# A change to a kernel

A Trainium2 kernel in raw Bass. Each change is traced through the code before it is run; then its result is given, and at the end why.

## The inputs

From the reference program:

~~~python
D_MODEL = 1024
BATCH = 1
SEQ = 512
DEPTH = 2
CHUNK = 64
N_MIXERS = 2
N_A = (DEPTH + 1) // 2
N_B = DEPTH // 2
D_RNN = D_MODEL
RG_BLOCKS = 4
RG_BW = D_RNN // RG_BLOCKS
CONV_W = 4
RG_C = 8.0
SB_HEADS = 16
SB_HEAD_DIM = D_MODEL // SB_HEADS
Q_BLOCK = 128
D_FF = int(math.ceil(8 * D_MODEL / 3 / 256) * 256)
RMS_EPS = 1e-6
GRID_W = 64
HEAD_DIM = 64
BLOCK = 128
A_HEADS = 8
A_KV = 2
B_HEADS = 8
B_KV = 2
WINDOW = 128
C_HEADS = 16
NA_ROWS = 8
NA_COLS = 16
MEM_LEN = 256
M_HEADS = 4
M_HEAD_DIM = 128
MEM_W = M_HEADS * M_HEAD_DIM
REL_BUCKETS = 32
REL_MAX_DIST = 128
ROPE_THETA = 10000.0
EPS = 1e-6
MIX_EVEN = A_HEADS * HEAD_DIM + B_HEADS * HEAD_DIM + MEM_W
MIX_ODD = C_HEADS * HEAD_DIM + MEM_W
SPLIT_EVEN = [A_HEADS * HEAD_DIM, A_KV * HEAD_DIM, A_KV * HEAD_DIM,
              B_HEADS * HEAD_DIM, B_KV * HEAD_DIM, B_KV * HEAD_DIM,
              MEM_W, MIX_EVEN]
IN_EVEN = sum(SPLIT_EVEN)
IN_ODD = sum(SPLIT_ODD)
N_EVEN = (DEPTH + 1) // 2
def setup_inputs(seed=0):
    out = dict(first_inputs(seed))
    for name, value in second_inputs(seed + 1).items():
        if name != "x":
            out[name + "_2"] = value
    return out
def setup_inputs(seed=0):
    import zlib
    import numpy as np
    out = dict(_drawn_inputs(seed))
    spreads = {}
    factors = {'norm_mix_g': 3.058,
     'norm_ffn_g': 2.798,
     'a_b_r': 8.0,
     'a_b_i': 8.0,
     'final_g': 2.829,
     'norm_gain_2': 5.211,
     'mem_norm_gain_2': 8.0,
     'q_norm_a_2': 8.0,
     'k_norm_a_2': 8.0,
     'sink_b_2': 8.0,
     'rel_bias_2': 3.503}
    for name, (base, spread) in spreads.items():
        noise = np.random.default_rng([zlib.crc32(name.encode()), seed]).standard_normal(out[name].shape)
        drawn = base * np.exp(spread * noise) if base else spread * noise
        out[name] = __import__('jax').numpy.asarray(drawn.astype(out[name].dtype))
    for name, factor in factors.items():
        out[name] = (out[name] * factor).astype(out[name].dtype)
    return out
~~~

## The kernel

This version passes the check below. Parts that the changes do not touch are left out, as marked.

~~~python
import math
from contextlib import ExitStack
import numpy as np
import concourse.bass as bass
from concourse import mybir
ACT = mybir.ActivationFunctionType
ALU = mybir.AluOpType
AX = mybir.AxisListType
F32 = mybir.dt.float32
F32R = mybir.dt.float32r
P = 128
S = 512
D = 1024
KD = D // P
# ... lines 15 to 49 left out
def wait(eng, sem, value):
    if not isinstance(value, int) or value > 0:
        eng.wait_ge(sem, value)
STICK, GQA, WIN, MEMA, NBR = "stick", "gqa", "win", "mem", "nbr"
# ... lines 54 to 66 left out
NORMS = {n: i for i, n in enumerate(("mem", "mix0", "ffn0", "mix1", "ffn1", "final", "even", "odd", "final2"))}
SQUARES = {n: 8 * (i if i < NORMS["even"] else i - 1) for n, i in NORMS.items()}
# ... lines 69 to 94 left out
def program(nc, a):
    with ExitStack() as ctx:
        def sb(name, shape, dt=F32):
            return ctx.enter_context(nc.sbuf_tensor(name, shape, dt))
        def sem(name):
            return ctx.enter_context(nc.semaphore(name))
        def dram(name, shape):
            return nc.dram_tensor(name, shape, F32, kind="Internal").ap()
        X = sb("X", [P, KD, S])
# ... lines 104 to 112 left out
        ones = sb("ones", [P, P])
        sq = sb("sq", [P, 2, S])
        acc = sb("acc", [P, S])
        rstd = sb("rstd", [P, S])
        warm = sb("warm", [P, 1])
        root_col = sb("root_col", [P, 2, 8])
        gs = sb("gs", [P, 2 * S + 4])
        rt = sb("rt", [P, S])
# ... lines 121 to 143 left out
        PT = part(6144, 2, 4 * S)
# ... lines 145 to 147 left out
        beta = [scr[:, 10240:11264], sq.rearrange("p a b -> p (a b)")]
# ... lines 149 to 152 left out
        Em = [[Em0[:, 0, :], Em0[:, 1, :]], [sq.rearrange("p a b -> p (a b)")[:, 0:8 * 112],
# ... lines 154 to 157 left out
        yt, xr, rf = acc, gx, rm
        ring = [QT[:, 0, :], QT[:, 1, :], sq[:, 0, :], sq[:, 1, :]]
# ... lines 160 to 162 left out
        ps = [ctx.enter_context(nc.psum_tensor(f"ps{i}", [P, S], F32)) for i in range(2)]
        sc, tr = (ctx.enter_context(nc.psum_tensor(n, [P, 2, S], F32)) for n in ("sc", "tr"))
# ... lines 165 to 168 left out
        w_in = [sem("w_in0"), sem("w_in1")]
        w_hi, w_lo = sem("w_hi"), sem("w_lo")
        w_used = sem("w_used")
        taken = sem("taken")
        mem_in, v_in, k_in = [sem("mem_in0"), sem("mem_in1")], sem("v_in"), sem("k_in")
        x_in = [sem(f"x_in{m}") for m in range(KD)]
        c_in, rope_in, rel_in = sem("c_in"), sem("rope_in"), sem("rel_in")
        sq_ok, acc_ok = sem("sq_ok"), sem("acc_ok")
        ms_ok, std_ok, rc_ok, rs_ok, bc_ok = (sem(n) for n in ("ms_ok", "std_ok", "rc_ok", "rs_ok", "bc_ok"))
        sg_ok, sg2_ok, acc2_ok = sem("sg_ok"), sem("sg2_ok"), sem("acc2_ok")
        prod_ok = sem("prod_ok")
        hh_ok, h_ok, r_ok = sem("hh_ok"), sem("h_ok"), sem("r_ok")
        xr_ok, gfe_ok, th_ok = sem("xr_ok"), sem("gfe_ok"), sem("th_ok")
        s_gate, gs_ok, qs_ok = sem("s_gate"), sem("gs_ok"), sem("qs_ok")
        x_ok, xf_ok = sem("x_ok"), sem("xf_ok")
        s_silu, s_prod = sem("s_silu"), sem("s_prod")
        yh_ok, y_ok = sem("yh_ok"), sem("y_ok")
        lam_e, lam_ok, dv = sem("lam_e"), sem("lam_ok"), sem("dv")
        xe_ok, ge_ok, xc_ok, ri_mm = sem("xe_ok"), sem("ge_ok"), sem("xc_ok"), sem("ri_mm")
        ri_ok, at_ok, m2_ok, mult_ok = sem("ri_ok"), sem("at_ok"), sem("m2_ok"), sem("mult_ok")
        yr_ok, wri_in, a_ok, pad_ok = sem("yr_ok"), sem("wri_in"), sem("a_ok"), sem("pad_ok")
        t_s, t_nm, t_e, t_p, t_t, t_pt = (sem(n) for n in ("t_s", "t_nm", "t_e", "t_p", "t_t", "t_pt"))
        t_in, t_nr = sem("t_in"), sem("t_nr")
        t_av = sem("t_av")
        v_tp, v_ok = sem("v_tp"), sem("v_ok")
        sb_ok, yt_ok = sem("sb_ok"), sem("yt_ok")
        one_ok = sem("one_ok")
        qa_ms, qa_std, qa_rc, qa_rs, qa_bc, qa_qn, qa_sw, qa_t, q_ok, k_ok = (
            sem(n) for n in ("qa_ms", "qa_std", "qa_rc", "qa_rs", "qa_bc", "qa_qn", "qa_sw", "qa_t", "q_ok", "k_ok"))
        ka_own, kb_ok, rf_ok, ns_ok = sem("ka_own"), sem("kb_ok"), sem("rf_ok"), sem("ns_ok")
        rel_mm, rel_ok, rel_st = sem("rel_mm"), sem("rel_ok"), sem("rel_st")
        ew_in, en_in = [sem("ew_in0"), sem("ew_in1")], [sem("en_in0"), sem("en_in1")]
# ... lines 201 to 206 stand in the diff
        @block.sync
        def _(sp):
            def load(u, slot, src):
                wait(sp, w_lo, u - 1)
                sp.dma_start(Wr[:, slot, 0:src.shape[1]], src).then_inc(w_in[slot], 16)
            sp.dma_start(vec[:, :], a["vec"]).then_inc(v_in, 16)
            for pos, row in enumerate(HEAD):
                load(pos, pos % 2, a["w8"][row])
                if pos < 2:
                    ms = slice(4 * pos, 4 * pos + 4)
                    sp.dma_start(memX[:, ms, :], a["mem"][:, ms, :]).then_inc(mem_in[pos], 16)
                if 3 <= pos < 11:
                    sp.dma_start(X[:, pos - 3, :], a["x"][:, pos - 3, :]).then_inc(x_in[pos - 3], 16)
            row0 = {}
            for name, kc, n in STREAM:
# ... lines 222 to 225 left out
                if name == "even_in":
                    for j in range(n):
                        load(u0 + j, j % 2, w[row + EVEN_ROWS[j]])
                    continue
# ... lines 230 to 237 stand in the diff
        def _(pool):
            for dst, src in ((ident[:, :], "ident"), (ones[:, :], "ones")):
                pool.dma_start(dst, a[src]).then_inc(c_in, 16)
            pool.wait_ge(mem_in[1], 16)
# ... lines 242 to 255 left out
            for i in range(12):
                m = i - 3
                if 1 <= m < KD:
                    pool.wait_ge(sq_ok, SQUARES["mix0"] + m + 1)
                    pool.wait_ge(acc_ok, SQUARES["mix0"] + m)
                    pool.tensor_tensor(acc[:, :], acc[:, :], sq[:, m % 2, :], ALU.add).then_inc(acc_ok, 1)
# ... lines 262 to 295 left out
            def mask_bias(i, hp, par):
# ... lines 297 to 300 left out
                for lo, hi, off in ((16, 48, 0), (0, 48, 32), (0, 32, 80)):
                    w = hi - lo
                    n = w // 16
                    pool.tensor_tensor(Em[par][hp][:, 8 * off:8 * (off + w)].rearrange("p (n k c) -> p n k c", n=n, k=8),
                                       e3[:, :, lo:hi].rearrange("p k (n c) -> p n k c", n=n),
                                       nmask[:, off:off + w].rearrange("p (n c) -> p n c", n=n).unsqueeze(2)
                                       .to_broadcast([P, n, 8, 16]), ALU.add).then_inc(em_ok, 1)
# ... lines 308 to 316 left out
            for hp in range(2):
                mask_bias(0, hp, 0)
            pool.wait_ge(acc_ok, SQUARES["odd"] + KD)
            with pool.Fori(0, 3) as it:
                next_bias(2 * it + 1, 1)
# ... lines 322 to 327 stand in the diff
                hi, lo = Wh[:, slot, k * P:(k + 1) * P], Wl[:, slot, k * P:(k + 1) * P]
                pe.matmul(bank[:, 0:n], hi, rh[:, k, :], start=(k == 0), stop=False)
                pe.matmul(bank[:, 0:n], hi, rl[:, k, :], start=False, stop=False)
                return pe.matmul(bank[:, 0:n], lo, rh[:, k, :], start=False, stop=(k == kc - 1))
            def unit(u, slot, bank, kc=KD, rh=Hh, rl=Hl, n=S, ready=None, after=None):
                pe.wait_ge(w_lo, u + 1)
                for k in range(kc):
                    if ready:
                        pe.wait_ge(ready[0], ready[1] + k + 1)
                    mm = products(slot, bank, k, kc, rh, rl, n)
                    if k == kc - 1:
                        mm.then_inc(w_used, 1)
                    if after and k in after:
                        after[k]()
            def first_units(u, banks, norm):
                if norm in AFTER:
                    pe.wait_ge(x_ok, X0[AFTER[norm]] + 7)
                unit(u, 0, banks[0], ready=(h_ok, SPLITS[norm]), after={6: lambda: mean_square(norm, later=True)})
                if norm in AFTER:
                    pe.wait_ge(x_ok, X0[AFTER[norm]] + 8)
                unit(u + 1, 1, banks[1], after={3: lambda: spread(norm)})
            def mean_square(name, n=S, later=False):
                pe.wait_ge(acc_ok, SQUARES[name] + 8)
                if NORMS[name] == 0:
                    pe.wait_ge(c_in, 2 * 16)
                for c in range(n // P):
                    mm = pe.matmul(ps[6][:, c:c + 1], acc[:, c * P:(c + 1) * P], ones[:, 0:1], start=True, stop=True)
                mm.then_inc(ms_ok, 1)
                if not later:
                    spread(name, n)
            def spread(name, n=S, diag=rstd, bank=ps[6]):
                for c in range(n // P):
                    pe.wait_ge(rs_ok, ROOTS[name] + c + 1)
                    mm = pe.matmul(bank[:, c * P:(c + 1) * P], ones[:, :], diag[:, c * P:(c + 1) * P],
                                   start=True, stop=True)
                mm.then_inc(bc_ok, 1)
# ... lines 364 to 373 left out
            def begin(name, m, k0, k1):
                u, kc = UNIT0[name] + m, OUT_KC[name]
                if k0 == 0:
                    pe.wait_ge(w_lo, u + 1)
                for k in range(k0, k1):
                    pe.wait_ge(y_ok, OUT_Y[name] + k + 1)
                    mm = products(m, ps[m], k, kc, Yh, Yl, S)
                    if k == kc - 1:
                        mm.then_inc(w_used, 1)
# ... lines 383 to 397 left out
            def transpose_v(vt, n, bank=ps[7]):
                for c in range(n):
                    mm = pe.transpose(bank[:, c * P:(c + 1) * P], vt[:, c * P:(c + 1) * P], ident[:, :])
                mm.then_inc(v_tp, 1)
            def scores(kind, g, par, t, grp=0, first=False, queries=None):
# ... lines 403 to 411 left out
                for c0, c1 in zip(cuts, cuts[1:]):
                    for h in range(2):
                        lo, hi = 64 * h, 64 * h + 64
                        keys = {GQA: KT[lo:hi, grp, c0:c1], WIN: KT2[lo:hi, grp, c0:c1]}.get(kind, KT[lo:hi, par, c0:c1])
                        mm = pe.matmul(sc[:, h, c0 - k0:c1 - k0], queries[lo:hi, b * P:(b + 1) * P], keys,
                                       start=True, stop=True)
                        if c1 == k1:
                            mm.then_inc(t_s, 1)
            def turn(kind, g, t):
                pe.wait_ge(t_p, g + 2)
                wait(pe, t_pt, g)
                for h in range(2):
                    for n in range(len(key_chunks(kind, block_of(kind, t)))):
                        mm = pe.transpose(tr[:, h, n * P:(n + 1) * P], Pb[:, 2 * (t % 2) + h, n * P:(n + 1) * P], ident[:, :])
                mm.then_inc(t_t, 2)
# ... lines 427 to 430 left out
            def mem_turn(g, j):
                pe.wait_ge(t_p, g + 1)
                wait(pe, t_pt, g - 1)
                for n in range(2):
                    mm = pe.transpose(tr[:, j % 2, n * P:(n + 1) * P], Pb[:, j % 4, n * P:(n + 1) * P], ident[:, :])
                mm.then_inc(t_t, 1)
            def values(g, par, h, o):
# ... lines 438 to 440 left out
                for c in range(2):
                    mm = pe.matmul(ps[6][:, :], memVa[:, c, m * P:(m + 1) * P], PT[:, h, c * S:(c + 1) * S],
                                   start=(c == 0), stop=(c == 1), skip_group_check=True)
                mm.then_inc(t_av, 1)
            def values_pair(kind, g, par, o, grp, v_need):
# ... lines 446 to 448 left out
                for c in range(4):
                    q0, q1 = query_range(kind, c)
                    for h in range(2):
                        vb, off = {STICK: (par, h), NBR: (par, h), GQA: (0, grp), WIN: (1, grp)}[kind]
                        mm = pe.matmul(ps[6][64 * h:64 * h + 64, q0:q1],
                                       Vn[:, vb, c * P + 64 * off:c * P + 64 * off + 64], PT[:, h, c * S + q0:c * S + q1],
                                       start=(c == 0), stop=(c == 3), skip_group_check=True)
                        if c == 3:
                            mm.then_inc(t_av, 1)
            def pump(j, nu, u0, t0, slot0):
                for x in range(j * nu, (j + 1) * nu):
# ... lines 460 to 463 left out
                    mm = products((slot0 + q) % 2, ps[(slot0 + q) % 2], k, KD, Hh, Hl, S)
                    if k == 7:
                        mm.then_inc(w_used, 1)
# ... lines 467 to 484 left out
            def gates(n):
# ... lines 486 to 490 left out
                for t in range(4):
                    for k in range(2):
                        mm = pe.matmul(ps[4 + t][:, :], wri[:, t // 2, k, (t % 2) * P:(t % 2 + 1) * P], xc[:, k, :],
                                       start=(k == 0), stop=(k == 1))
                    mm.then_inc(ri_mm, 1)
            for n in range(RB):
                for q in range(4):
# ... lines 498 to 503 left out
                    if n == 0 and q == 0:
                        unit(u0, 0, ps[0], ready=(h_ok, SPLITS["mix0"]),
                             after={1: lambda: mean_square("mix0", later=True), 6: lambda: spread("mix0")})
# ... lines 507 to 524 left out
            begin("rg_out", 0, 0, 6)
            turn_mem(15)
            begin("rg_out", 1, 0, 4)
            begin("rg_out", 0, 6, 8)
            begin("rg_out", 1, 4, 8)
# ... lines 530 to 537 left out
            def pairs8(seg, kind, name, nu, nv0):
                g0, o0, ub, tb = STEP0[seg], OUT0[seg], UNIT0[name], TAKEN0[name]
                pe.wait_ge(taken, tb)
                first_units(ub, ps, "mix1" if kind == STICK else "odd")
                plain_units(name, 2, 1)
                def pair(i, par, first, last):
                    n_pump = (0 if kind == STICK else 1) if last else nu
# ... lines 545 to 547 left out
                    for t in range(4):
# ... lines 549 to 552 left out
                        pumped(2 * t)
                        if t == 0:
                            pe.wait_ge(taken, nu * i + (tb + 3))
                            wait(pe, v_ok, i + nv0)
                            transpose_v(VT[:, par, :], 4)
# ... lines 558 to 566 stand in the diff
                    pair(2 * it + 1, 1, False, False)
                    pair(2 * it + 2, 0, False, False)
# ... lines 569 to 581 stand in the diff
                pe.wait_ge(taken, TAKEN0[name] + first_q - 1)
                u = UNIT0[name] + first_q
                pe.wait_ge(w_lo, u + 1)
                for k in range(8):
                    mm = products(u % 2, ps[u % 2], k, KD, Hh, Hl, S)
                    if k == 5:
                        turn(kind, g - 2, 3)
                mm.then_inc(w_used, 1)
                values_pair(kind, g - 1, 1, o, grp, v_need)
            def mem_heads(seg, name, first_q, out):
# ... lines 592 to 617 left out
                begin(out, 0, 0, 3)
                mem_turn(g0 + 14, 6)
                begin(out, 0, 3, 6)
                mem_turn(g0 + 15, 7)
                begin(out, 0, 6, 8)
                values(g0 + 15, 1, 1, OUT0[seg] + 3)
                pe.wait_ge(taken, TAKEN0[name] + first_q + 8)
                begin(out, 0, 8, 10)
                begin(out, 1, 0, 5)
                begin(out, 0, 10, 12)
                begin(out, 1, 5, 12)
            pairs8("stick", STICK, "sb_qkv", 3, 8)
            out_proj("sb_out", KD, Y0["sb"])
            ffn(1)
            def two_mean_squares():
                mean_square("final", later=True)
                pe.wait_ge(acc2_ok, KD)
                for c in range(4):
                    mm = pe.matmul(ps[7][:, c:c + 1], sg[:, c * P:(c + 1) * P], ones[:, 0:1], start=True, stop=True)
                mm.then_inc(ms_ok, 1)
            ub, tb = UNIT0["even_in"], TAKEN0["even_in"]
            pe.wait_ge(k_in, 48)
            def head_mean(r):
                pe.wait_ge(qs_ok, r + 1)
                for c in range(4):
                    mm = pe.matmul(ps[7][:, 8 * r + 2 * c:8 * r + 2 * c + 2], Pb[:, 2 + r % 2, c * P:(c + 1) * P],
                                   blk_mean[:, 0:P:DH], start=True, stop=True)
                mm.then_inc(qa_ms, 1)
            def head_spread(r, diag=rstd, bank=ps[7]):
                pe.wait_ge(qa_rs, r + 1)
                for c in range(4):
                    mm = pe.matmul(bank[:, c * P:(c + 1) * P], diag[:, c * P:(c + 1) * P], ident[:, :],
                                   start=True, stop=True)
                mm.then_inc(qa_bc, 1)
# ... lines 652 to 657 left out
            spread("final", diag=gx, bank=ps[7])
# ... lines 659 to 665 left out
            def spread_query():
                pe.wait_ge(rf_ok, 1)
                head_spread(1, acc, ps[6])
# ... lines 669 to 671 left out
            unit(ub + 2, 0, ps[2], after={2: lambda: spread("even"), 5: first_means, 7: lambda: head_mean(1)})
# ... lines 673 to 708 left out
            g = STEP0["mem0"]
            end_pair(WIN, g, OUT0["gqa"] + 7, 1, 18, "even_in", 23)
            mem_heads("mem0", "even_in", 20, "even_out")
            out_proj("even_out", MIXC, Y0["even"])
# ... lines 713 to 719 stand in the diff
                if kc == 0:
                    return
                act.wait_ge(w_in[slot], 8 * (u - slot) + 16)
                wait(act, w_used, u - 1)
                act.activation(Wh[:, slot, 0:kc * P], Wr[:, slot, 0:kc * P], ACT.Copy).then_inc(w_hi, 1)
            def square(norm, m, src, n=S):
                wait(act, acc_ok, SQUARES[norm] + m - 1)
                act.activation(sq[:, m % 2, 0:n], src, ACT.Square).then_inc(sq_ok, 1)
            def root(norm, n=S):
                act.wait_ge(ms_ok, NORMS[norm] + 1)
                act.activation(root_col[:, 0, 0:n // P], ps[6][:, 0:n // P], ACT.Sqrt, bias=v_col("eps"),
                               scale=1.0 / D).then_inc(std_ok, 1)
            def row_scale(norm, dst=rt, bank=ps[6], n=S):
                act.wait_ge(bc_ok, NORMS[norm] + 1)
                act.activation(dst[:, 0:n], bank[:, 0:n], ACT.Copy).then_inc(r_ok, 1)
            def chunk_hi(dst, src, gain):
                act.activation(dst, src, ACT.Copy, scale=gain).then_inc(hh_ok, 1)
            def out_proj(name, norm):
                u0, x0 = UNIT0[name], X0[name]
                for m in range(KD):
                    split(u0 + m + 2, m % 2, kc_of(u0 + m + 2))
                    if norm and m == 0:
                        act.activation(warm[:, :], v_col("eps"), ACT.Sqrt)
                    if norm:
                        act.wait_ge(x_ok, x0 + m + 1)
                        if norm == "final":
                            act.wait_ge(gfe_ok, 1)
                            chunk_hi(Hh[:, m, :], X[:, m, :], gfe[:, m:m + 1])
# ... lines 748 to 753 stand in the diff
            def ffn_in(name, chunks, p0, ybase, begun=False):
                u0 = UNIT0[name]
                def body(c, par, kc0, kc1):
                    split(2 * c + u0, 0, kc0)
                    act.wait_ge(s_gate, c + p0)
                    act.activation(sq[:, par, :], sq[:, par, :], ACT.Silu).then_inc(s_silu, 1)
                    split(2 * c + (u0 + 1), 1, kc1)
                    act.wait_ge(s_prod, c + p0)
                    act.activation(Yh[:, c - 1, :], ht[:, par, :], ACT.Copy).then_inc(yh_ok, 1)
# ... lines 763 to 767 left out
            def ffn(layer, norm):
                p0, y0 = 22 * layer, Y0[f"ffn{layer}"]
                root(f"ffn{layer}")
# ... lines 771 to 775 left out
                out_proj(f"down{layer}b", norm)
            def exps(kind, g, t, i=0):
                w = P * len(key_chunks(kind, block_of(kind, t)))
                if kind == STICK:
                    act.wait_ge(t_s, g + 2)
                    wait(act, t_p, g - 2)
                    for dst, scale in ((beta, DH ** -0.5), (keep, -DH ** -0.5)):
                        ins = act.activation(dst[t % 2][:, 0:2 * w].rearrange("p (h w) -> p h w", h=2), sc[:, :, 0:w],
                                             ACT.Sigmoid, scale=scale)
                    ins.then_inc(t_e, 2)
                    return
                for h in range(2):
                    j, x = 2 * t + h, 2 * (t % 2) + h
                    if kind == GQA:
                        act.wait_ge(t_nm, NM0["gqa"] + (g - STEP0["gqa"]) + 2)
                        wait(act, t_t, g - 2)
                        act.activation(Pb[:, x, 0:w], sc[:, h, 0:w], ACT.Exp, bias=stat[:, 1, j:j + 1], scale=DH ** -0.5,
# ... lines 793 to 795 left out
                    if kind == WIN:
                        act.activation(stat[:, 4, j:j + 1], v_col("sink", 2 * i + h), ACT.Exp, bias=stat[:, 1, j:j + 1])
                    act.activation(Pb[:, x, 0:w], Pb[:, x, 0:w], ACT.Exp, bias=stat[:, 1, j:j + 1], scale=-1.0,
                                   accum_out=stat[:, 2, j:j + 1]).then_inc(t_e, 1)
            def copy_t(kind, g, t):
# ... lines 801 to 804 left out
                act.activation(PT.rearrange("p h (c q) -> p h c q", c=4)[:, :, cs[0]:cs[0] + n, b * P:(b + 1) * P],
                               tr[:, :, 0:n * P].rearrange("p h (c q) -> p h c q", c=n), ACT.Copy).then_inc(t_pt, 2)
            def mem_exps(seg, g, j):
                act.wait_ge(t_nm, NM0[seg] + (g - STEP0[seg]) + 1)
                wait(act, t_t, g - 3)
                act.activation(Pb[:, j % 4, 0:MEM], sc[:, j % 2, 0:MEM], ACT.Exp, bias=stat[:, 1, j:j + 1],
                               scale=P ** -0.5, accum_out=stat[:, 2, j:j + 1]).then_inc(t_e, 1)
            def mem_copy_t(g, j):
                b = j % 4
                act.wait_ge(t_t, g + 1)
                act.activation(PT[:, j // 4, :].rearrange("p (c q) -> p c q", c=4)[:, 0:2, b * P:(b + 1) * P],
                               tr[:, j % 2, 0:MEM].rearrange("p (c q) -> p c q", c=2), ACT.Copy).then_inc(t_pt, 1)
            def y_hi(o, chunk):
                act.wait_ge(yt_ok, o + 1)
                act.activation(Yh[:, chunk, :], yt[:, :], ACT.Copy).then_inc(yh_ok, 1)
            def copy_v(nv, par, bank=ps[7]):
# ... lines 821 to 832 stand in the diff
                square("mem", m, memX[:, m, :], MEM)
            split(3, 1, KD)
            root("mem", MEM)
            split(4, 0, KD)
            row_scale("mem", rm, n=MEM)
            def store_v(i):
                act.wait_ge(v_tp, (i - 3) if i < 8 else (i - 7))
                wait(act, m_st[i % 4], 16 * (i // 4))
                act.activation(memO[:, i % 4, :], ps[7 if i < 12 else 6 + i % 2][:, 0:MEM], ACT.Copy)                    .then_inc(v_ok, 1)
            for i in range(3, 12):
                split(i + 2, i % 2, KD)
                if i < 11:
                    act.wait_ge(x_in[i - 3], 16)
                    chunk_hi(Hh[:, i - 3, :], X[:, i - 3, :], v_col("mix0", i - 3))
                    square("mix0", i - 3, X[:, i - 3, :])
                if 5 <= i <= 8:
                    store_v(i - 1)
            root("mix0")
            row_scale("mix0")
            u0 = UNIT0["rg_in"]
            def rg_hi(n):
                for q in range(2):
                    act.wait_ge(yr_ok, 2 * n + q + 1)
                    act.activation(Yh[:, 2 * n + q, :], yr[:, q, :], ACT.Copy).then_inc(yh_ok, 1)
            def rg_decay(n, between=None):
                act.wait_ge(ri_ok, 4 * n + 4)
                act.wait_ge(lam_ok, 2)
                for q in range(2):
                    if q and between:
                        between()
                    act.activation(ga[:, q, :], gr[:, q, :], ACT.Exp, scale=lt[:, 6, 2 * n + q:2 * n + q + 1]).then_inc(a_ok, 1)
                    act.activation(gt[:, q, :], gr[:, q, :], ACT.Tanh, scale=lt[:, 7, 2 * n + q:2 * n + q + 1]).then_inc(a_ok, 1)
                act.wait_ge(a_ok, 4 * n + 4)
                act.activation(a2, ga, ACT.Square).then_inc(at_ok, 1)
            def rg_root(n):
                act.wait_ge(m2_ok, n + 1)
                act.activation(gt, gt, ACT.Sqrt).then_inc(mult_ok, 1)
            for n in range(RB):
                for q in range(2):
                    split(u0 + 4 * n + q + 2, q, KD)
                if n == 0:
                    act.wait_ge(lam_ok, 1)
                    act.activation(lt[:, 1, :], lt[:, 0, :], ACT.Exp, scale=-1.0).then_inc(lam_e, 1)
# ... lines 876 to 881 left out
                for t in range(4):
                    act.wait_ge(ri_mm, 4 * n + t + 1)
                    act.activation((gr, gi)[t // 2][:, t % 2, :], ps[4 + t][:, :], ACT.Sigmoid,
                                   bias=v_col(("b_r", "b_i")[t // 2], 2 * n + t % 2)).then_inc(ri_ok, 1)
# ... lines 886 to 911 left out
            def pairs8(seg, kind, name, nu, nv0, tags, y0):
                g0, o0, ub, tb = STEP0[seg], OUT0[seg], UNIT0[name], TAKEN0[name]
                norm = "mix1" if kind == STICK else "odd"
# ... lines 915 to 917 left out
                if kind == NBR:
                    act.activation(rf[:, :], ps[6][:, :], ACT.Copy, scale=DH ** -0.5).then_inc(rf_ok, 1)
# ... lines 920 to 983 left out
            out_proj("sb_out", "ffn1")
            ffn(1, "final")
            root("final")
            act.wait_ge(prod_ok, 2)
            act.activation(root_col[:, 0, 4:8], root_col[:, 0, 4:8], ACT.Sqrt, bias=v_col("eps"), scale=1.0 / D)\
                .then_inc(std_ok, 1)
            def head_roots(r0, r1):
                act.wait_ge(qa_ms, r1)
                act.activation(head_col[:, r0:r1, :], ps[7][:, 8 * r0:8 * r1].rearrange("p (r c) -> p r c", c=8), ACT.Sqrt,
                               bias=v_col("eps")).then_inc(qa_std, 1)
            def other_half(kt, grp):
                own, other = 64 * grp, 64 - 64 * grp
                return act.activation(kt[other:other + 64, grp, :], kt[own:own + 64, grp, :], ACT.Copy)
# ... lines 997 to 1002 left out
            act.wait_ge(bc_ok, NORMS["even"] + 1)
            act.activation(rf[:, :], ps[6][:, :], ACT.Copy).then_inc(rf_ok, 1)
# ... lines 1005 to 1049 left out
            y_hi(OUT0["mem0"] - 1, 7)
            mem_heads("mem0", "even_in", 20, 0)
            out_proj("even_out", "odd")
            pairs8("nbr", NBR, "odd_in", 4, 18, ("qn", "kn", "vn", "gate"), Y0["odd"])
            split(UNIT0["odd_in"] + 33, 1, KD)
# ... lines 1055 to 1061 stand in the diff
                if kc == 0:
                    return
                dve.wait_ge(w_hi, u + 1)
                w = slice(0, kc * P)
                dve.tensor_tensor(Wl[:, slot, w], Wr[:, slot, w], Wh[:, slot, w].bitcast(F32), ALU.subtract).then_inc(w_lo, 1)
            def add_square(norm, m, n=S):
                base = SQUARES[norm] + m
                dve.wait_ge(sq_ok, base + 1)
                if m == 0:
                    dve.tensor_copy(acc[:, 0:n], sq[:, 0, 0:n]).then_inc(acc_ok, 1)
                else:
                    dve.wait_ge(acc_ok, base)
                    dve.tensor_tensor(acc[:, 0:n], acc[:, 0:n], sq[:, m % 2, 0:n], ALU.add).then_inc(acc_ok, 1)
            def add_scaled(m):
# ... lines 1076 to 1078 left out
                else:
                    dve.wait_ge(acc2_ok, m)
                    dve.tensor_tensor(sg[:, :], sg[:, :], ht[:, m % 2, :], ALU.add).then_inc(acc2_ok, 1)
            def inverse_root(norm, n=S):
                dve.wait_ge(std_ok, NORMS[norm] + 1)
                dve.reciprocal(root_col[:, 1, 0:n // P], root_col[:, 0, 0:n // P]).then_inc(rc_ok, 1)
                dve.wait_ge(rc_ok, NORMS[norm] + 1)
                for c in range(n // P):
                    dve.tensor_scalar(rstd[:, c * P:(c + 1) * P], ident[:, :], root_col[:, 1, c:c + 1], None, ALU.mult)\
                        .then_inc(rs_ok, 1)
# ... lines 1089 to 1106 stand in the diff
                u0, x0, b0 = UNIT0[name], X0[name], OUT_BANK[name]
                for m in range(KD):
                    dve.wait_ge(w_used, u0 + m + 1)
                    if name in DOWNS:
                        wait(dve, x_ok, x0 + m)
                        dve.tensor_tensor(xr[:, :], ps[b0 + m % 2][:, :], rt[:, :], ALU.mult).then_inc(xr_ok, 1)
                        dve.wait_ge(xr_ok, DOWNS[name] + m + 1)
                        dve.tensor_tensor(X[:, m, :], X[:, m, :], xr[:, :], ALU.add).then_inc(x_ok, 1)
                    else:
                        if name == "even_out":
                            if m == 0:
                                dve.wait_ge(rf_ok, 1)
                            dve.scalar_tensor_tensor(X[:, m, :], X[:, m, :], v_col("final", m), rf[:, :],
                                                     ALU.mult, ALU.mult).then_inc(xf_ok, 1)
                            dve.wait_ge(xf_ok, m + 1)
                        dve.tensor_tensor(X[:, m, :], X[:, m, :], ps[b0 + m % 2][:, :], ALU.add).then_inc(x_ok, 1)
                    split(u0 + m + 2, m % 2, kc_of(u0 + m + 2))
                    if nrm:
                        norm_lo(nrm, m)
            def ffn_in(name, chunks, p0, y0, begun=False):
                u0 = UNIT0[name]
                def body(c, par, kc0, kc1):
                    dve.wait_ge(w_used, 2 * c + (u0 - 1))
                    dve.tensor_tensor(sq[:, par, :], ps[par][:, :], rt[:, :], ALU.mult).then_inc(s_gate, 1)
# ... lines 1131 to 1134 left out
                    dve.tensor_tensor(ht[:, par, :], sq[:, par, :], ps[2 + par][:, :], ALU.mult).then_inc(s_prod, 1)
# ... lines 1136 to 1144 left out
            def ffn(layer, nrm):
                p0, y0 = 22 * layer, Y0[f"ffn{layer}"]
                inverse_root(f"ffn{layer}")
# ... lines 1148 to 1152 left out
                out_proj(f"down{layer}b", nrm)
            def before_exp(kind, g, t, i=0, par=0):
                b = block_of(kind, t)
                w = P * len(key_chunks(kind, b))
                if kind == STICK:
# ... lines 1158 to 1160 left out
                    dve.tensor_tensor(both[:, :, w - P:w], both[:, :, w - P:w],
                                      below.unsqueeze(1).to_broadcast([P, 2, P]), ALU.mult).then_inc(t_in, 2)
# ... lines 1163 to 1174 left out
                if kind == GQA:
                    inner = IN0["gqa"] + (g - STEP0["gqa"])
                    two = slice(2 * t, 2 * t + 2)
                    dve.tensor_reduce(stat[:, 0, two], sc[:, :, 0:w], AX.X, ALU.max).then_inc(t_in, 2)
# ... lines 1179 to 1182 left out
                for h in range(2):
                    j, x = 2 * t + h, 2 * (t % 2) + h
                    if kind == WIN:
                        off = {0: P}.get(b, 0)
                        bias, least = Ew[:, 2 * (i % 2) + h, off:off + w], nsink[:, 2 * i + h:2 * i + h + 1]
                    else:
                        off = (0, 32, 32, 80)[b]
                        bias, least = Em[par][h][:, 8 * off:8 * off + w], 3e38
                    dve.tensor_tensor_reduce(Pb[:, x, 0:w], sc[:, h, 0:w], bias, -1.0, least, ALU.add, ALU.min,
                                             stat[:, 1, j:j + 1]).then_inc(sb_ok, 1)
            def after_exp(kind, g, t):
                if kind == STICK:
# ... lines 1195 to 1200 left out
                if kind == WIN:
                    dve.tensor_tensor(stat[:, 2, two], stat[:, 2, two], stat[:, 4, two], ALU.add).then_inc(t_nr, 2)
# ... lines 1203 to 1208 left out
            def mem_before_exp(seg, g, j):
                inner = IN0[seg] + (g - STEP0[seg])
                dve.wait_ge(t_s, g + 1)
                dve.tensor_reduce(stat[:, 0, j:j + 1], sc[:, j % 2, 0:MEM], AX.X, ALU.max).then_inc(t_in, 1)
# ... lines 1213 to 1221 left out
            def mixed(kind, heads_done, gate_t, y_done):
                if gate_t is not None:
                    dve.wait_ge(th_ok, y_done + (1 - Y0["even"]))
                    dve.scalar_tensor_tensor(sg[:, :], sg[:, :], 1.0, gx[:, :], ALU.add, ALU.mult).then_inc(sg_ok, 1)
# ... lines 1226 to 1236 left out
                elif kind == STICK:
                    dve.tensor_copy(yt[:, :], ps[6][:, :]).then_inc(yt_ok, 1)
                else:
                    dve.tensor_tensor(yt[:, :], ps[6][:, :], sg[:, :], ALU.mult).then_inc(yt_ok, 1)
            def y_lo(chunk, count):
# ... lines 1242 to 1251 stand in the diff
                add_square("mem", m, MEM)
            split(3, 1, KD)
            dve.wait_ge(c_in, 2 * 16)
            inverse_root("mem", MEM)
# ... lines 1256 to 1268 left out
            for i in range(3, 12):
                split(i + 2, i % 2, KD)
                take_mem(i, i % 4)
                if i < 11:
                    m = i - 3
                    chunk_lo(Hl[:, m, :], X[:, m, :], v_col("mix0", m), Hh[:, m, :], SPLITS["mix0"] + m + 1)
                if i == 3:
                    add_square("mix0", 0)
            inverse_root("mix0")
# ... lines 1278 to 1286 left out
            def decay_rates():
                dve.wait_ge(lam_e, 1)
                link(dve.tensor_scalar(lt[:, 2, :], lt[:, 1, :], 2.0, None, ALU.add))
# ... lines 1290 to 1293 left out
                for d in (13, 11, 9, 7, 5, 3):
                    link(dve.scalar_tensor_tensor(lt[:, 3, :], lt[:, 3, :], 1.0 / d, lt[:, 2, :], ALU.add, ALU.mult))
                link(dve.scalar_tensor_tensor(lt[:, 3, :], lt[:, 3, :], 1.0, lt[:, 1, :], ALU.add, ALU.mult))
                link(dve.tensor_scalar(lt[:, 4, :], lam, 0.0, 8.0, ALU.min, ALU.mult))
                link(dve.scalar_tensor_tensor(lt[:, 6, :], lt[:, 3, :], -16.0, lt[:, 4, :], ALU.mult, ALU.add))
# ... lines 1299 to 1304 left out
            def conv(n, q):
                dve.wait_ge(w_used, u0 + 4 * n + q + 1)
                dve.tensor_tensor(xp[:, q, 3:3 + S], ps[q][:, :], rt[:, :], ALU.mult).then_inc(xe_ok, 1)
# ... lines 1308 to 1310 left out
                link(dve.tensor_scalar(xc[:, q, :], xp[:, q, 3:3 + S], v_col("conv_w", 24 + c), v_col("conv_b", c),
                                       ALU.mult, ALU.add))
                for tap in (2, 1, 0):
                    ins = dve.scalar_tensor_tensor(xc[:, q, :], xp[:, q, tap:tap + S], v_col("conv_w", 8 * tap + c),
                                                   xc[:, q, :], ALU.mult, ALU.add)
# ... lines 1316 to 1323 left out
            def rg_square(n):
                dve.wait_ge(at_ok, n + 1)
                dve.scalar_tensor_tensor(gt, a2, 1.0, gt, ALU.add, ALU.mult).then_inc(m2_ok, 1)
# ... lines 1327 to 1338 left out
            def rg_gate(n, q):
                dve.wait_ge(w_used, u0 + 4 * n + q + 3)
                wait(dve, yr_ok, 2 * n)
                dve.tensor_tensor(ge[:, q, :], ps[2 + q][:, :], rt[:, :], ALU.mult).then_inc(gs_ok, 1)
# ... lines 1343 to 1370 left out
            def take(tag, u, slot, par=0, prior=0):
                dve.wait_ge(w_used, u + 1)
                bank = ps[slot][:, :]
                if tag == "gate":
                    wait(dve, sg_ok, prior)
                    dve.scalar_tensor_tensor(gx[:, :], bank, 0.5, rt[:, :], ALU.mult, ALU.mult).then_inc(taken, 1)
                elif tag in ("q", "k", "v"):
                    dst = {"q": QT, "k": KT, "v": VT}[tag][:, par, :]
                    dve.tensor_tensor(dst, bank, rt[:, :], ALU.mult).then_inc(taken, 1)
                elif tag == "mq":
                    dve.tensor_tensor(ring[par], bank, rt[:, :], ALU.mult).then_inc(taken, 1)
# ... lines 1382 to 1386 left out
                elif tag in ("kn", "vn"):
                    dve.tensor_tensor((KT if tag == "kn" else VT)[:, par, :].rearrange("p (g r c) -> p g r c", g=4, r=GR),
                                      bank.rearrange("p (r g c) -> p g r c", g=4, r=GR),
                                      rt[:, :].rearrange("p (r g c) -> p g r c", g=4, r=GR), ALU.mult).then_inc(taken, 1)
# ... lines 1391 to 1400 left out
                elif tag == "raw":
                    dve.tensor_tensor(raw[par], bank, rt[:, :], ALU.mult).then_inc(taken, 1)
            def pairs8(seg, kind, name, nu, y0, tags):
                g0, o0, ub, tb = STEP0[seg], OUT0[seg], UNIT0[name], TAKEN0[name]
                norm = "mix1" if kind == STICK else "odd"
                inverse_root(norm)
                split(ub + 2, 0, KD)
                dve.wait_ge(r_ok, SCALES[norm])
# ... lines 1409 to 1446 left out
            def mem_heads(seg, name, first_q, y0):
                g0, o0, ub = STEP0[seg], OUT0[seg], UNIT0[name]
                for q in range(4):
# ... lines 1450 to 1453 left out
                    dve.tensor_tensor((QT, KT2)[q // 2][:, q % 2, :], ps[u % 2][:, :], rt[:, :], ALU.mult).then_inc(taken, 1)
# ... lines 1455 to 1487 left out
            dve.wait_ge(std_ok, NORMS["final"] + 1)
            dve.reciprocal(root_col[:, 1, 0:4], root_col[:, 0, 0:4]).then_inc(rc_ok, 1)
            dve.wait_ge(rc_ok, NORMS["final"] + 1)
            dve.wait_ge(ms_ok, NORMS["even"] + 1)
            dve.tensor_tensor(root_col[:, 0, 4:8], ps[7][:, 0:4], root_col[:, 1, 0:4], ALU.mult).then_inc(prod_ok, 1)
            dve.wait_ge(prod_ok, 1)
            dve.tensor_tensor(root_col[:, 0, 4:8], root_col[:, 0, 4:8], root_col[:, 1, 0:4], ALU.mult).then_inc(prod_ok, 1)
            dve.wait_ge(std_ok, NORMS["even"] + 1)
            dve.reciprocal(root_col[:, 1, 4:8], root_col[:, 0, 4:8]).then_inc(rc_ok, 1)
            dve.wait_ge(rc_ok, NORMS["even"] + 1)
            dve.tensor_tensor(root_col[:, 1, 4:8], root_col[:, 1, 4:8], root_col[:, 1, 0:4], ALU.mult).then_inc(prod_ok, 1)
# ... lines 1499 to 1509 left out
            def expand(r, dst=rstd):
                dve.tensor_copy(dst[:, :].rearrange("p (n d) -> p n d", d=DH),
                                head_col[:, r, :].unsqueeze(2).to_broadcast([P, 8, DH])).then_inc(qa_rs, 1)
            def normalize(r, gain, bank=ps[7]):
# ... lines 1514 to 1516 left out
                dve.scalar_tensor_tensor(turned[r][0], raw[r], v_col(gain), bank[:, :], ALU.mult, ALU.mult).then_inc(qa_qn, 1)
# ... lines 1518 to 1523 left out
            def rotate_other(r, bank=ps[7]):
# ... lines 1525 to 1529 left out
                if r:
                    dve.tensor_tensor(raw[r], cosine, n, ALU.add).then_inc(q_ok, 1)
# ... lines 1532 to 1543 left out
            dve.tensor_tensor(relv, ps[5][0:8, :], band, ALU.add).then_inc(rel_ok, 1)
            take("v", ub + 2, 2)
            dve.wait_ge(bc_ok, NORMS["even"] + 1)
            head_inverse(0, 2, 1)
            expand(0)
            expand(1, acc)
# ... lines 1550 to 1603 left out
            out_proj("even_out", "odd")
            pairs8("nbr", NBR, "odd_in", 4, Y0["odd"], ("qn", "kn", "vn", "gate"))
            split(UNIT0["odd_in"] + 33, 1, KD)
            mixed(NBR, STEP0["mem1"] // 4, TAKEN0["odd_in"] + 32, Y0["odd"] + 7)
# ... lines 1608 to 1614 stand in the diff
    t = {"ident": np.eye(P, dtype=f), "ones": np.ones((P, P), f)}
    blk = np.where(p // DH == c // DH, f(1.0 / DH), f(0))
    swp = (p == (c ^ 16)).astype(f)
    t["consts"] = np.stack([blk, swp, (c < p).astype(f)], axis=1)
# ... lines 1619 to 1643 left out
def kernel(**inputs):
# ... lines 1645 to 1667 left out
    by_name = {"mem": np.concatenate(mem), "rg_in": w_in[rg], "rg_out": units(x["a_w_out"][0]),
               "sb_qkv": interleave(qkv[0:8], qkv[8:16], qkv[16:24]), "sb_out": units(x["b_w_out"][0]),
# ... lines 1670 to 1683 left out
    vec = {"mix0": cols(x["norm_mix_g"][0]), "mix1": cols(x["norm_mix_g"][1]), "ffn0": cols(x["norm_ffn_g"][0]),
           "ffn1": cols(x["norm_ffn_g"][1]), "final": cols(x["final_g"]), "even": cols(x["norm_gain_2"][0]),
           "odd": cols(x["norm_gain_2"][1]), "memg": cols(x["mem_norm_gain_2"]), "final2": cols(x["final_norm_gain_2"]),
# ... lines 1687 to 1704 left out
~~~

## The check

Each version is built for the chip and then run in the instruction-level simulator with its race detector on. The run must end, and the outputs must be finite and agree with the reference within bounds. A version can fail by a data race, a semaphore race, a deadlock, NaN or inf, wrong values, a read of memory that it has not written, or a refusal by the build. The simulator fills memory that was never written with NaN and refuses most reads of bytes that still belong to an earlier tile.

## Change 1, to the kernel above

~~~diff
--- before.py
+++ after.py
@@ -201,6 +201,7 @@
         em_ok = sem("em_ok")
         m_st = [sem(f"m_st{i}") for i in range(4)]
         m_in, fin = sem("m_in"), sem("fin")
+        ms2_ok, sum_ok, xg_ok, rfin_ok, xp_ok = sem("ms2_ok"), sem("sum_ok"), sem("xg_ok"), sem("rfin_ok"), sem("xp_ok")
         block = ctx.enter_context(nc.Block())
         def v_col(name, i=0):
             return vec[:, VEC[name] + i:VEC[name] + i + 1]
@@ -230,8 +231,11 @@
                 with sp.Fori(0, n // 2) as it:
                     for slot in range(2):
                         load(2 * it + (u0 + slot), slot, w[2 * it + (row + slot)])
-            for m in range(KD):
-                sp.wait_ge(xf_ok, 8 + m + 1)
+            for m in (0, 1, 6, 2, 3, 7, 4, 5):
+                if m < 6:
+                    sp.wait_ge(xf_ok, 8 + m // 2 + 1)
+                else:
+                    sp.wait_ge(xp_ok, m - 5)
                 sp.dma_start(a["out"][m], X[:, m, :]).then_inc(fin, 16)
             sp.wait_ge(fin, 16 * KD)
         @block.gpsimd
@@ -322,6 +326,10 @@
                 next_bias(2 * it + 2, 0)
             next_bias(7, 1)
             load_mem(1, "mem1", 8 + 8 + 2 + 8)
+            for m in (6, 7):
+                pool.wait_ge(xg_ok, m + 1)
+                pool.wait_ge(rfin_ok, 1)
+                pool.tensor_tensor(X[:, m, :], X[:, m, :], rt[:, :], ALU.mult).then_inc(xp_ok, 1)
         @block.tensor
         def _(pe):
             def products(slot, bank, k, kc, rh, rl, n, first_k=0):
@@ -558,9 +566,11 @@
                         if t == 1 and not first:
                             values_pair(kind, g - 3, 1 - par, i + (o0 - 1), 0, i + nv0)
                         if last and kind == STICK and t:
-                            begin("sb_out", 0, 2 * t - 2, 2 * t)
+                            begin("sb_out", *((0, 2, 4), (0, 4, 6), (1, 0, 2))[t - 1])
                         if not (first and t == 0):
                             turn(kind, g - 2, (t - 1) % 4)
+                        if last and kind == STICK and t == 0:
+                            begin("sb_out", 0, 0, 2)
                         pumped(2 * t + 1)
                 pair(0, 0, True, False)
                 with pe.Fori(0, 3) as it:
@@ -569,13 +579,14 @@
                 pair(7, 1, False, True)
                 g = g0 + 64
                 if kind == STICK:
+                    begin("sb_out", 1, 2, 3)
                     begin("sb_out", 0, 6, 7)
                     turn(kind, g - 2, 3)
-                    begin("sb_out", 1, 0, 1)
+                    begin("sb_out", 1, 3, 4)
                     values_pair(kind, g - 1, 1, o0 + 7, 0, nv0 + 8)
-                    begin("sb_out", 1, 1, 4)
+                    begin("sb_out", 1, 4, 7)
                     begin("sb_out", 0, 7, 8)
-                    begin("sb_out", 1, 4, 8)
+                    begin("sb_out", 1, 7, 8)
                 else:
                     end_pair(kind, g, o0 + 7, 0, nv0 + 8, name, 32)
             def end_pair(kind, g, o, grp, v_need, name, first_q):
@@ -713,7 +724,14 @@
             pairs8("nbr", NBR, "odd_in", 4, 18)
             mem_heads("mem1", "odd_in", 32, "odd_out")
             out_proj("odd_out", MIXC, Y0["odd"])
-            mean_square("final2")
+            pe.wait_ge(acc_ok, SQUARES["final2"] + KD - 1)
+            for c in range(4):
+                mm = pe.matmul(ps[6][:, c:c + 1], acc[:, c * P:(c + 1) * P], ones[:, 0:1], start=True, stop=True)
+            pe.wait_ge(sq_ok, SQUARES["final2"] + KD)
+            for c in range(4):
+                mm = pe.matmul(ps[6][:, 4 + c:5 + c], sq[:, 1, c * P:(c + 1) * P], ones[:, 0:1], start=True, stop=True)
+            mm.then_inc(ms_ok, 1)
+            spread("final2")
         @block.scalar
         def _(act):
             def split(u, slot, kc):
@@ -748,6 +766,9 @@
                         elif norm != "final2":
                             chunk_hi(Hh[:, m, :], X[:, m, :], v_col(norm, m))
                         square(norm, m, X[:, m, :])
+                        if norm == "final2" and m < KD - 1:
+                            act.wait_ge(sq_ok, SQUARES[norm] + m + 1)
+                            act.activation(X[:, m, :], X[:, m, :], ACT.Copy, scale=v_col("final2", m)).then_inc(xg_ok, 1)
                         if norm == "final":
                             wait(act, acc2_ok, m - 1)
                             act.activation(ht[:, m % 2, :], X[:, m, :], ACT.Square, scale=v_col("final", m)).then_inc(sg2_ok, 1)
@@ -821,12 +842,13 @@
                 act.wait_ge(v_tp, nv)
                 act.activation(Vn[:, par, :], bank[:, :], ACT.Copy).then_inc(v_ok, 1)
             split(0, 0, KD)
-            split(1, 1, KD)
             act.wait_ge(v_in, 16)
-            act.activation(warm[:, :], v_col("eps"), ACT.Sqrt)
             for m in range(KD):
                 act.wait_ge(mem_in[m // 4], 16)
                 chunk_hi(memHh[:, m, :], memX[:, m, :], v_col("memg", m))
+                if m == 3:
+                    split(1, 1, KD)
+            act.activation(warm[:, :], v_col("eps"), ACT.Sqrt)
             for m in range(KD):
                 if m == 4:
                     split(2, 0, KD)
@@ -1055,7 +1077,11 @@
             y_hi(OUT0["mem1"] - 1, 7)
             mem_heads("mem1", "odd_in", 32, 0)
             out_proj("odd_out", "final2")
-            root("final2")
+            act.wait_ge(sum_ok, 1)
+            act.activation(root_col[:, 0, 0:4], root_col[:, 1, 0:4], ACT.Sqrt, bias=v_col("eps"), scale=1.0 / D).then_inc(std_ok, 1)
+            act.activation(X[:, KD - 1, :], X[:, KD - 1, :], ACT.Copy, scale=v_col("final2", KD - 1)).then_inc(xg_ok, 1)
+            act.wait_ge(bc_ok, NORMS["final2"] + 1)
+            act.activation(rt[:, :], ps[6][:, :], ACT.Copy).then_inc(rfin_ok, 1)
         @block.vector
         def _(dve):
             def split(u, slot, kc):
@@ -1089,18 +1115,24 @@
             def chunk_lo(dst, src, gain, hi, count):
                 dve.wait_ge(hh_ok, count)
                 dve.scalar_tensor_tensor(dst, src, gain, hi.bitcast(F32), ALU.mult, ALU.subtract).then_inc(h_ok, 1)
-            def final_norm(name, gain, xf0):
-                inverse_root(name)
-                dve.wait_ge(bc_ok, NORMS[name] + 1)
-                for m in range(KD):
-                    dve.scalar_tensor_tensor(X[:, m, :], X[:, m, :], v_col(gain, m), ps[6][:, :],
-                                             ALU.mult, ALU.mult).then_inc(xf_ok, 1)
+            def final_norm():
+                dve.wait_ge(ms_ok, NORMS["final2"] + 1)
+                dve.tensor_copy(root_col[:, 0, 4:8], ps[6][:, 4:8]).then_inc(sum_ok, 1)
+                dve.wait_ge(sum_ok, 1)
+                dve.tensor_tensor(root_col[:, 1, 0:4], ps[6][:, 0:4], root_col[:, 0, 4:8], ALU.add).then_inc(sum_ok, 1)
+                inverse_root("final2")
+                dve.wait_ge(bc_ok, NORMS["final2"] + 1)
+                dve.wait_ge(xg_ok, KD - 2)
+                for m in range(0, 6, 2):
+                    dve.tensor_tensor(X[:, m:m + 2, :], X[:, m:m + 2, :], ps[6][:, :].unsqueeze(1).to_broadcast([P, 2, S]),
+                                      ALU.mult).then_inc(xf_ok, 1)
             def norm_lo(nrm, m):
                 if nrm == "final":
                     chunk_lo(Hl[:, m, :], X[:, m, :], gfe[:, m:m + 1], Hh[:, m, :], SPLITS["even"] + m + 1)
                 elif nrm != "final2":
                     chunk_lo(Hl[:, m, :], X[:, m, :], v_col(nrm, m), Hh[:, m, :], SPLITS[nrm] + m + 1)
-                add_square(nrm, m)
+                if nrm != "final2" or m < KD - 1:
+                    add_square(nrm, m)
                 if nrm == "final":
                     add_scaled(m)
             def out_proj(name, nrm):
@@ -1242,10 +1274,11 @@
                 dve.wait_ge(yh_ok, count)
                 dve.tensor_tensor(Yl[:, chunk, :], yt[:, :], Yh[:, chunk, :].bitcast(F32), ALU.subtract).then_inc(y_ok, 1)
             split(0, 0, KD)
-            split(1, 1, KD)
             dve.wait_ge(v_in, 16)
             for m in range(KD):
                 chunk_lo(memHl[:, m, :], memX[:, m, :], v_col("memg", m), memHh[:, m, :], m + 1)
+                if m == 3:
+                    split(1, 1, KD)
             for m in range(KD):
                 if m == 4:
                     split(2, 0, KD)
@@ -1608,7 +1641,7 @@
             y_lo(7, Y0["odd"] + 8)
             mem_heads("mem1", "odd_in", 32, Y0["odd"])
             out_proj("odd_out", "final2")
-            final_norm("final2", "final2", 8)
+            final_norm()
 def tables():
     f = np.float32
     p, c = np.arange(P)[:, None], np.arange(P)[None, :]
~~~

### Trace

1. Hunks in order.
 - Five new semaphores: ms2_ok, sum_ok, xg_ok, rfin_ok, xp_ok.
 - sync: the stores run in order 0,1,6,2,3,7,4,5 on xf_ok and xp_ok.
 - gpsimd: X[6] and X[7] are multiplied by rt, with xp_ok incremented.
 - PE stick pairs: the `begin("sb_out", …)` pieces move (ps[0], ps[1]).
 - PE tail: final2 sums come from acc (ps[6] columns 0–3) and sq[:,1] (columns 4–7), then `spread`.
 - ACT out_proj: X[m] is scaled by the gain, with xg_ok.
 - ACT and DVE head: `split(1, 1, KD)` moves behind m == 3, and the warm Sqrt moves.
 - ACT tail: a root read from root_col[:,1,0:4], the X[7] gain, and a copy ps[6] → rt.
 - DVE `final_norm`: adds the two column sums, inverts the root, and runs three two-chunk products. `norm_lo` skips the m = 7 add.

2. Semaphore names. ms2_ok has no printed use and no wait, so it is harmless. The printed list plus five appears well below 256, though the left-out lines prevent an exact total.

3. Stores. even_out increments xf_ok once per chunk, so it stands at 8. DVE then adds three. For m = 0 and 1 the wait is 8+0+1 = 9, for m = 2 and 3 it is 10, for m = 4 and 5 it is 11. Each matches the product over m:m+2. For m = 6 the wait is xp_ok ≥ 1, for m = 7 it is 2; pool writes 6 and then 7. All eight stores increment fin, giving 128 = 16*KD. The counts agree.

4. Pool products. Wait `xg_ok, m + 1` is 7 for X[6] and 8 for X[7]. ACT increments xg_ok for m = 0..6 inside out_proj and for m = 7 in the tail, so 7 covers X[6] and 8 covers X[7]. rfin_ok ≥ 1 follows the write of rt. Both operands are in SBUF, which GpSimd may read. DVE touches only X[0:6], so the chunks are disjoint.

5. In-place gain on ACT. Does `act.activation(X[:, m, :], X[:, m, :], …)` overwrite X[m] before its square has read it? `act.wait_ge(sq_ok, SQUARES[norm] + m + 1)` sits between them for m = 0 to 6. For m = 7 the sum_ok wait stands behind ms_ok, which stands behind PE's `sq_ok, SQUARES["final2"] + KD`. The square has finished in either case.

6. PE tail sums. `add_square` is skipped at m = 7, so acc_ok ends at SQUARES+7, which equals `SQUARES["final2"] + KD - 1`. The last square goes to sq[:, 7%2] = sq[:,1]. ACT's square for m = 7 waits acc_ok ≥ base+6, so the m = 5 square in that slot has been added. The eight columns of ps[6] are separate one-matmul groups with start set. The Trainium skill's PSUM page says start clears bits and not data, so the earlier columns survive. One ms_ok increment follows the last matmul, which is what the DVE wait of NORMS+1 counts.

7. The DVE/ACT handshake on the sum. DVE runs:
 `dve.tensor_copy(root_col[:, 0, 4:8], ps[6][:, 4:8]).then_inc(sum_ok, 1)` → sum_ok = 1.
 `dve.wait_ge(sum_ok, 1)`.
 `dve.tensor_tensor(root_col[:, 1, 0:4], ps[6][:, 0:4], root_col[:, 0, 4:8], ALU.add).then_inc(sum_ok, 1)` → sum_ok = 2.
 ACT runs `act.wait_ge(sum_ok, 1)` and then reads `root_col[:, 1, 0:4]` into the Sqrt. Does value 1 mean the sum has landed? No: 1 is reached by the copy into root_col[:,0,4:8]; the bytes ACT reads are written by the instruction that raises it to 2. Is there any other edge from that add to ACT's read? The preceding ACT waits in out_proj, among them x_ok, acc_ok and sq_ok, are all earlier than the add. The later link goes the opposite way, std_ok from ACT to DVE. So the write of root_col[:,1,0:4] by DVE and its read by ACT are unordered: both engines are released by the same increment.

8. What ACT could find there. root_col[:,1,0:4] last held reciprocal values from the "odd" norm, so an early read would be finite but stale. The race detector does not need the stale case to occur; the missing order is present on every schedule.

9. ps[6] after the spread. DVE's products read ps[6] after bc_ok, and ACT's copy to rt reads ps[6] after the same bc_ok. The skill's PSUM page counts simultaneous reads by two engines of one bank and quadrant as a collision. Nothing orders these two; whether the checker reports read against read is not shown. ACT does the X[7] gain before its bc_ok wait, which does not order the pair. This lies later than step 7.

10. The rest of `final_norm`. `inverse_root` waits std_ok, then rewrites root_col[:,1,0:4] after ACT's Sqrt has read it. The products wait `xg_ok, KD - 2` = 6, covering X[0..5]. Only one operand is in PSUM, which VectorE permits.

11. Head reorder. Act: chunk_hi m = 0..3, then split(1). DVE: chunk_lo m = 0..3 on hh_ok 1..4, then split(1) on w_hi ≥ 2. The same order on both sides, and loads 0 and 1 need no w_lo. No cycle appears in it. The warm Sqrt still follows the v_in wait.

12. Stick pieces. In the last pair t = 0 does (0,0,2), then (0,2,4), (0,4,6), (1,0,2). Afterwards come (1,2,3), (0,6,7), (1,3,4), (1,4,7), (0,7,8), (1,7,8). Each unit covers k = 0..7 once and in order, and unit 0 finishes first, so w_used counts hold. ps[0] and ps[1] are free because t == 0 waits `taken` at 3*7+tb+3 = tb+24, all 24 units. y_ok up to 6 needs pair 5's values, issued in pair 6. The ACT and DVE lines that split unit 1 during the last pair are left out, so nothing is concluded from them.

13. Weighing. The certain fault is the sum_ok threshold: ACT's Sqrt reads root_col[:,1,0:4] with no order after DVE's add. The possible ps[6] overlap comes later and falls in the same class. Nothing printed stops the run earlier. The forecast is a data race on root_col reported at the final norm.

Verdict before the run: it fails with a data race (chance of passing: 4 in 100).

### Result

The version failed with a data race.

~~~text
RaceCondition: Single-core race (core 0)
READ(root_col) without proper synchronization with prior op WRITE(root_col) which is DVE instruction #1694, but this READ is only synchronized with DVE instructions through #1693.
Prior Instruction I-12975 : DVE TensorTensor wait:S[sum_ok]>=1 out=[dt.float32@root_col_set+8:[[16, 128], [1, 4]]] in=[dt.float32@ps6_set:[[512, 128], [1, 4]], dt.float32@root_col_set+4:[[16, 128], [1, 4]]] op=AluOpType.add  update:S[sum_ok]++1
Current Instruction I-9719 : ACT Activation wait:S[sum_ok]>=1 out=[dt.float32@root_col_set:[[16, 128], [1, 4]]] in=[dt.float32@root_col_set+8:[[16, 128], [1, 4]], dt.float32@vec_set+146:[[147, 128], [1, 1]], 0.0009765625, 0] func=ActivationFunctionType.Sqrt  update:S[std_ok]++1
~~~

## Trying a fix

Step 7 found this fault. The prior write is DVE #1694, the TensorTensor into root_col+8, which raises sum_ok to 2. The ACT Sqrt waits only for 1, so its read is synchronized through #1693, the copy. The Sqrt has to wait for 2.

~~~diff
--- before.py
+++ after.py
@@ -1078,5 +1078,5 @@
             mem_heads("mem1", "odd_in", 32, 0)
             out_proj("odd_out", "final2")
-            act.wait_ge(sum_ok, 1)
+            act.wait_ge(sum_ok, 2)
             act.activation(root_col[:, 0, 0:4], root_col[:, 1, 0:4], ACT.Sqrt, bias=v_col("eps"), scale=1.0 / D).then_inc(std_ok, 1)
             act.activation(X[:, KD - 1, :], X[:, KD - 1, :], ACT.Copy, scale=v_col("final2", KD - 1)).then_inc(xg_ok, 1)
~~~

At 2, sum_ok shows that the add has written root_col[:, 1, 0:4]. DVE reaches 2 without waiting for ACT, so no deadlock arises, and its later reciprocal still follows std_ok. The other new counts, xg_ok, rfin_ok, xp_ok and xf_ok, agree with their waits. Two risks remain: ACT and DVE both read ps[6] after bc_ok, and the moved sb_out pieces rest partly on left-out lines. Neither gives a certain fault, so a pass is likely. Chance of passing: 86 in 100.

The patched version failed with a data race.

~~~text
PsumBankConflict: PSUM bank conflict (core 0): DVE READ(ps6) and the earlier Activation READ(ps6) both use PSUM bank 6, partitions 0-31, and nothing orders them: the earlier instruction is Activation instruction #1060 and engine DVE is only synchronized with Activation instructions through #1058. Two engines may not access one 2048-byte PSUM bank within the same 32-partition quadrant at the same time, reads included and whether or not their bytes overlap (here partitions 0-127 on Activation and 0-127 on DVE): the bank is one single-ported RAM per partition and the hardware does not arbitrate. On trn2 the NEFF runs to completion and NRT reports TRAINIUM_NC_ERROR_TYPE_PSUM_COLLISION (NRT_EXEC_COMPLETED_WITH_ERR, code 1004), a colliding read can return corrupted data and a colliding Activation or DVE write is mostly dropped; measured for every pairing of a PE write, an Activation read or write and a DVE read or write in one block, clean across quadrants and across banks. Order the two with a semaphore wait, or put them on different banks. (neuron-cc's scheduler fences such pairs, in a p
~~~

### A second try, on top of the first

The first fault is gone: the run now reaches a conflict, which step 9 raised, that the missing order on root_col had hidden. ACT's tail issues the Sqrt, the X[7] gain and then the copy of ps[6] into rt; counted so, Activation #1060 is the copy and #1058 the Sqrt, which std_ok orders before DVE. DVE's first product reads ps[6] after bc_ok and xg_ok at 6. ACT's copy waits for the same bc_ok, and neither count covers that copy. The change added this second reader of bank 6. A repair can order the two readers. rfin_ok is raised when the copy has finished, so DVE waits for it before the products. Making ACT wait for the products instead would hold rt, X[6] and X[7] behind all three.

~~~diff
--- before.py
+++ after.py
@@ -1123,4 +1123,5 @@
                 inverse_root("final2")
                 dve.wait_ge(bc_ok, NORMS["final2"] + 1)
+                dve.wait_ge(rfin_ok, 1)
                 dve.wait_ge(xg_ok, KD - 2)
                 for m in range(0, 6, 2):
~~~

rfin_ok follows ACT's last read of ps[6], so all three products come after it. No cycle arises: the copy needs the X[7] gain and bc_ok, and bc_ok needs only rs_ok, which DVE has already raised in inverse_root. Pool waits for the same count without changing it. DVE's two earlier reads of ps[6] precede ACT's Sqrt. What remains is a fault later in the stores or in Pool's products, whose counts agree, so a pass is likely. Chance of passing: 92 in 100.

The patched version passed the check.

The run confirms both waits together in the check; the patched version was not run on a chip. The patch cures both faults. It gives up the overlap of ACT's copy with DVE's products, which two readers of one bank could not keep. The first forecast's "Neither gives a certain fault" was false: nothing ordered the two readers of `ps[6]`. Its "DVE reaches 2 without waiting for ACT" holds only for ACT's tail: the add stands behind `ms_ok`, and so behind ACT's last square, which comes before ACT's wait on `sum_ok` and so closes no cycle. The moved `sb_out` pieces passed with the rest, not alone.

## Why change 1 failed

Two rules decide the case. Before the change ACT's `root("final2")` read `ps[6]` behind `ms_ok`, which PE raised after its last sum, so no intermediate count existed.

The second comes from the Trainium skill's PSUM page: two engines may not access one bank in the same quadrant at once, reads included. A shared wait on `bc_ok` orders each reader after PE's writes, but not the readers against each other. Before the change only DVE read `ps[6]` at that point.

A chip could be harmed by either. The engines run in parallel and are ordered only by semaphores. ACT could take the root of whatever `root_col[:, 1, 0:4]` held before the add, giving a wrong final scale. Colliding reads of `ps[6]` could return wrong data. How often either would happen is not run.

The trace in hindsight. Step 7 decided the first failure. Step 9 found the second, and left open only whether the checker reports read against read; the second run shows that it does. Step 9 rightly noted that the `X[7]` gain before ACT's `bc_ok` wait orders nothing between the readers. Step 13 called the overlap possible, although step 9 had already shown that no order existed.

Step 12 left the ACT and DVE splits of unit 1 open because their lines are left out, and step 2 left the semaphore total open. The patched version keeps the moved pieces and all five semaphores, and it passes.

To carry over. When a change makes one semaphore count two successive steps of the same engine, check that each consumer on another engine is ordered after the step that writes its operand, as by a wait for at least the count which that step reaches. Here the threshold 1 matched the helper copy and not the sum. When a change makes a second engine read or write a PSUM bank in a quadrant that another engine accesses, check also that semaphores order the two accesses, two reads included; a common wait on the producer does not.
